# A change to a kernel

A Trainium2 kernel in Tile for eight cores. Each change is traced through the code before it is run; then its result is given, and at the end why.

## The reference

~~~python
import jax, jax.numpy as jnp
from jax import lax
import numpy as np
D_MODEL = 1024
BATCH = 1
SEQ = 1024
DEPTH = 1
D_PLE = 256
GLA_HEADS = 4
GLA_DK = 64
GLA_DV = 128
GLA_KEY = GLA_HEADS * GLA_DK
GLA_VAL = GLA_HEADS * GLA_DV
GLA_GATE_RANK = 16
GLA_GATE_NORM = 16.0
GLA_CHUNK = 64
POOL_WINDOWS = (2, 4, 8, 16)
POOL_GROUPS = len(POOL_WINDOWS)
POOL_WIDTH = D_MODEL - GLA_VAL
POOL_GC = POOL_WIDTH // POOL_GROUPS
D_MIX = GLA_VAL + POOL_WIDTH
D_IN = 2 * GLA_KEY + 2 * GLA_VAL + GLA_GATE_RANK + POOL_WIDTH
D_FF = ((8 * D_MODEL + 3 * 256 - 1) // (3 * 256)) * 256
EPS = 1e-6
kernel_name = "hybrid_gla_multiscale_pool_block"
def rmsnorm(x, g):
    xf = x.astype(jnp.float32)
    y = xf * lax.rsqrt(jnp.mean(xf * xf, axis=-1, keepdims=True) + EPS)
    return (y * g.astype(jnp.float32)).astype(x.dtype)
def gla_chunked(q, k, v, gk):
    B, T, H, DK = q.shape
    DV = v.shape[-1]
    C = GLA_CHUNK
    N = T // C
    def to_chunks(a):
        return a.astype(jnp.float32).reshape(B, N, C, H, a.shape[-1]).transpose(1, 0, 3, 2, 4)
    qc = to_chunks(q) * (DK ** -0.5)
    kc = to_chunks(k)
    vc = to_chunks(v)
    bc = jnp.cumsum(to_chunks(gk), axis=3)
    mask = jnp.tril(jnp.ones((C, C), dtype=bool))[:, :, None]
    def step(S, inp):
        qi, ki, vi, bi = inp
        diff = bi[:, :, :, None, :] - bi[:, :, None, :, :]
        decay = jnp.exp(jnp.where(mask, diff, -jnp.inf))
        attn = jnp.einsum('bhid,bhjd,bhijd->bhij', qi, ki, decay)
        o = jnp.einsum('bhij,bhjv->bhiv', attn, vi) + \
            jnp.einsum('bhid,bhdv->bhiv', qi * jnp.exp(bi), S)
        b_last = bi[:, :, -1, :]
        S = jnp.exp(b_last)[..., None] * S + jnp.einsum(
            'bhjd,bhjv->bhdv', ki * jnp.exp(b_last[:, :, None, :] - bi), vi)
        return S, o
    S0 = jnp.zeros((B, H, DK, DV), jnp.float32)
    _, o = lax.scan(step, S0, (qc, kc, vc, bc))
    return o.transpose(1, 0, 3, 2, 4).reshape(B, T, H, DV)
def multiscale_pool(u, w_pool, pool_scale):
    B, T, _ = u.shape
    uf = u.astype(jnp.float32).reshape(B, T, POOL_GROUPS, POOL_GC)
    cs = jnp.cumsum(uf, axis=1)
    t = jnp.arange(T)
    outs = []
    for gi, w in enumerate(POOL_WINDOWS):
        c = cs[:, :, gi]
        prev = jnp.pad(c, ((0, 0), (w, 0), (0, 0)))[:, :T]
        cnt = jnp.minimum(t + 1, w).astype(jnp.float32)[None, :, None]
        outs.append((c - prev) / cnt - uf[:, :, gi])
    pooled = jnp.stack(outs, axis=2)
    y = jnp.einsum('btgc,gcd->btgd', pooled, w_pool.astype(jnp.float32))
    y = y.reshape(B, T, POOL_WIDTH) * pool_scale.astype(jnp.float32)
    return y.astype(u.dtype)
def setup_float32(seed: int = 0) -> dict:
    key = jax.random.key(0)
    ks = jax.random.split(key, 20)
    f32 = jnp.float32
    def nrm(k, shape, fan_in):
        return jax.random.normal(k, shape, f32) * (fan_in ** -0.5)
    def gain(k, shape):
        return 1.0 + 0.02 * jax.random.normal(k, shape, f32)
    return {
        "x": jax.random.normal(ks[0], (BATCH, SEQ, D_MODEL), f32),
        "p": jax.random.normal(ks[1], (DEPTH, BATCH, SEQ, D_PLE), f32),
        "ln_mix": gain(ks[2], (DEPTH, D_MODEL)),
        "w_in": nrm(ks[3], (DEPTH, D_MODEL, D_IN), D_MODEL),
        "w_gate_lr": nrm(ks[4], (DEPTH, GLA_GATE_RANK, GLA_KEY), GLA_GATE_RANK),
        "b_gate": 0.1 * jax.random.normal(ks[5], (DEPTH, GLA_KEY), f32),
        "gla_norm": gain(ks[6], (DEPTH, GLA_DV)),
        "w_pool": nrm(ks[7], (DEPTH, POOL_GROUPS, POOL_GC, POOL_GC), POOL_GC),
        "pool_scale": gain(ks[8], (DEPTH, POOL_WIDTH)),
        "w_out": nrm(ks[9], (DEPTH, D_MIX, D_MODEL), D_MIX),
        "ln_ffn": gain(ks[10], (DEPTH, D_MODEL)),
        "w_ffn_gate": nrm(ks[11], (DEPTH, D_MODEL, D_FF), D_MODEL),
        "w_ffn_up": nrm(ks[12], (DEPTH, D_MODEL, D_FF), D_MODEL),
        "w_ffn_down": nrm(ks[13], (DEPTH, D_FF, D_MODEL), D_FF),
        "ln_ple": gain(ks[14], (DEPTH, D_MODEL)),
        "w_ple_gate": nrm(ks[15], (DEPTH, D_MODEL, D_MODEL), D_MODEL),
        "w_ple_proj": nrm(ks[16], (DEPTH, D_PLE, D_MODEL), D_PLE),
        "ln_final": gain(ks[17], (D_MODEL,)),
    }
def reference_float32(x, p, ln_mix, w_in, w_gate_lr, b_gate, gla_norm, w_pool, pool_scale,
              w_out, ln_ffn, w_ffn_gate, w_ffn_up, w_ffn_down, ln_ple, w_ple_gate,
              w_ple_proj, ln_final):
    B, T, _ = x.shape
    splits = np.cumsum([GLA_KEY, GLA_KEY, GLA_VAL, GLA_VAL, GLA_GATE_RANK]).tolist()
    h = x
    for i in range(DEPTH):
        a = rmsnorm(h, ln_mix[i])
        z = a @ w_in[i]
        q, k, v, g_out, g_lr, u = jnp.split(z, splits, axis=-1)
        gk = jax.nn.log_sigmoid((g_lr @ w_gate_lr[i] + b_gate[i]).astype(jnp.float32)) / GLA_GATE_NORM
        o = gla_chunked(q.reshape(B, T, GLA_HEADS, GLA_DK),
                        k.reshape(B, T, GLA_HEADS, GLA_DK),
                        v.reshape(B, T, GLA_HEADS, GLA_DV),
                        gk.reshape(B, T, GLA_HEADS, GLA_DK))
        o = rmsnorm(o, gla_norm[i]).reshape(B, T, GLA_VAL).astype(h.dtype)
        o = o * jax.nn.silu(g_out)
        y_pool = multiscale_pool(u, w_pool[i], pool_scale[i])
        mix = jnp.concatenate([o, y_pool], axis=-1) @ w_out[i]
        h = h + mix
        f = rmsnorm(h, ln_ffn[i])
        h = h + (jax.nn.silu(f @ w_ffn_gate[i]) * (f @ w_ffn_up[i])) @ w_ffn_down[i]
        e = rmsnorm(h, ln_ple[i])
        h = h + jax.nn.sigmoid(e @ w_ple_gate[i]) * (p[i].astype(h.dtype) @ w_ple_proj[i])
    return rmsnorm(h, ln_final)
_drawn_inputs = setup_float32
def setup_float32(seed=0):
    import zlib
    import numpy as np
    out = dict(_drawn_inputs(seed))
    spreads = {}
    factors = {'ln_mix': 3.132,
     'b_gate': 3.434,
     'gla_norm': 66.372,
     'pool_scale': 59.291,
     'ln_ffn': 13.971,
     'ln_ple': 200.0,
     'ln_final': 23.755,
     'w_ple_gate': 24.136,
     'p': 8.0,
     'w_ple_proj': 8.0}
    for name, (base, spread) in spreads.items():
        noise = np.random.default_rng([zlib.crc32(name.encode()), seed]).standard_normal(out[name].shape)
        drawn = base * np.exp(spread * noise) if base else spread * noise
        out[name] = __import__('jax').numpy.asarray(drawn.astype(out[name].dtype))
    for name, factor in factors.items():
        out[name] = (out[name] * factor).astype(out[name].dtype)
    return out
def setup_inputs():
    return {k: jnp.asarray(v).astype(jnp.bfloat16) for k, v in setup_float32(0).items()}
def reference(**inputs):
    out = reference_float32(**{k: v.astype(jnp.float32) for k, v in inputs.items()})
    return jax.tree.map(lambda v: v.astype(jnp.bfloat16), out)
~~~

## The kernel

This version passes the check below. Lines that stand in the diff are not repeated here, as marked.

~~~python
import ml_dtypes
import numpy as np
from concourse import bass, mybir
from concourse.libnrt import (
    PhysicalAddress,
# ... lines 6 to 11 stand in the diff
OP = mybir.AluOpType
AF = mybir.ActivationFunctionType
AX = mybir.AxisListType
SYNC = mybir.DependencyInfo(mybir.DependencyClass.Sync, mybir.DependencyReason.DATA)
ALL = ("core_a", "core_b", "hbm")
EPS = 1e-6
WINDOWS = (2, 4, 8, 16)
def input_shard_spec():
    return {
        "x": (None, ALL, None),
        "p": (None, None, ALL, None),
        "w_ffn_gate": (None, None, "hbm"),
        "w_ffn_up": (None, None, "hbm"),
        "w_ffn_down": (None, "hbm", None),
    }
def _shared_constants():
    t = np.arange(128)
    upto = lambda n: (t[:, None] <= n).astype(np.float32)
    tri = (t[:, None] <= t[None, :]).astype(np.float32)
    ref = np.where(t < 64, 31, 95)
# ... lines 32 to 38 stand in the diff
    for core in range(8):
        for g, w in enumerate(WINDOWS):
            for i in range(128):
                cnt = min(core * 128 + i + 1, w)
                for j in range(i - cnt + 1, i + 1):
                    if j >= 0:
                        out[core, j, g * 128 + i] += 1.0 / cnt
                    else:
                        out[core, (core - 1) * 16 + 16 + j, 512 + g * 128 + i] += 1.0 / cnt
                out[core, i, g * 128 + i] -= 1.0
    return out.astype(ml_dtypes.bfloat16)
def _prefix_tables():
    out = np.zeros((8, 128, 72), np.float32)
    for core in range(8):
        for r in range(8):
            for s in range(8):
                out[core, :, r * 8 + s] = float(r < s < core)
# ... lines 56 to 61 stand in the diff
    V, A, G, T = nc.vector, nc.scalar, nc.gpsimd, nc.tensor
    with (
        tc.sbuf_pool(name="sb", bufs=1) as P,
        tc.psum_pool(name="ps", bufs=1) as PS,
    ):
        def sb(name, shape, dt=BF, tag=None):
            return P.tile(shape, dt, name=name, tag=tag or name)
        def mm(name="mm"):
            return PS.tile([128, 512], F32, name=name, tag="mm", bufs=4)
        def acc(name="acc"):
            return PS.tile([128, 512], F32, name=name, tag="acc", bufs=2)
# ... lines 73 to 95 stand in the diff
            for k in range(0, 8, 8 // ks):
# ... lines 97 to 106 stand in the diff
        load_win(0, 256)
        load_win(1552, 2064, 4)
        ptb = sb("ptb", [128, 1024])
        load(ptb[:], nc.inline_tensor(_pool_tables().reshape(1024, -1), name="pool_tbl")[bass.ds(pid * 128, 128)])
# ... lines 111 to 120 stand in the diff
        wg_d = ins["w_ffn_gate"][0].rearrange("(k p) n -> p k n", p=128)
        wu_d = ins["w_ffn_up"][0].rearrange("(k p) n -> p k n", p=128)
# ... lines 123 to 132 stand in the diff
        load(pt[:], ins["p"][0, 0])
        wpp = sb("wpp", [128, 2, 1024])
        load(wpp[:], ins["w_ple_proj"][0].rearrange("(k p) n -> p k n", p=128))
        wpg = sb("wpg", [128, 8, 1024])
        wpg_d = ins["w_ple_gate"][0].rearrange("(k p) n -> p k n", p=128)
        for k in range(8):
            load(wpg[:, k], wpg_d[:, k])
        lnf = sb("lnf", [128, 1024])
# ... lines 141 to 167 stand in the diff
            shared_outs=[t[:] for t in (blast_all, st_all, ut_all, f_recv, d_recv)],
            sems=5,
        ) as cc:
            s_bl, s_st, s_ut, s_f, s_d = cc.sems
            def to_partner(dst, src, sem):
                for arm in tc.SwitchCoreId([ENG.Pool], n=128):
                    d = arm.pa.phys ^ 1
                    pa = PhysicalAddress.from_phys(d)
                    cc.remote_dma_fused([bass.RemoteDMATransfer(
# ... lines 177 to 193 stand in the diff
            ps = mm("glr_ps")
            for k in range(8):
# ... lines 196 to 201 stand in the diff
            V.scalar_tensor_tensor(lg[:], in0=ps[:, 0:256], scalar=r1[:], in1=bg[:], op0=OP.mult, op1=OP.add)
            la = sb("la", [128, 256], F32)
            A.activation(la[:], lg[:], AF.Abs)
            A.activation(la[:], la[:], AF.Exp, scale=-1.0)
# ... lines 206 to 235 stand in the diff
                T.matmul(sps[b:b + 64, (h // 2) * 128:(h // 2) * 128 + 128], lhsT=khat[:, h * 64:h * 64 + 64],
                         rhs=v[:, h * 128:h * 128 + 128], start=True, stop=True)
            st = sb("st", [128, 256])
# ... lines 239 to 273 stand in the diff
                                blast_all[:, :, j].unsqueeze(1).to_broadcast([128, 8, 8]), op=OP.mult)
            wr = sb("wr", [128, 2, 8], F32)
# ... lines 276 to 302 stand in the diff
                T.matmul(yps[:, gs], lhsT=wpool[:, g], rhs=pT[:, gs], start=True, stop=True)
# ... lines 304 to 369 stand in the diff
                    T.matmul(ps[:], lhsT=act[who][:, j], rhs=wd[:, j, n * 512:n * 512 + 512], start=j == 0, stop=j == 10)
                return ps
            d_send = sb("d_send", [128, 1024])
            for n in range(2):
# ... lines 374 to 435 stand in the diff
~~~

## The check

Each version is built for the chip and then run in the instruction-level simulator with its race detector on. The run must end, and the outputs must be finite and agree with the reference within bounds. A version can fail by a data race, a semaphore race, a deadlock, NaN or inf, wrong values, a read of memory that it has not written, or a refusal by the build. The simulator fills memory that was never written with NaN and refuses most reads of bytes that still belong to an earlier tile. Tile gives a tile its slot at its first write; tiles of one tag take their slots in the order in which the code first writes them, while other ready work may be reordered; a deadlock over slots is found when the kernel is built.

## Change 1, to the kernel above

~~~diff
--- before.py
+++ after.py
@@ -6,6 +6,7 @@
     get_dma_mask_from_physical,
     logical_to_physical_core_id,
 )
+from concourse.masks import make_identity
 BF = mybir.dt.bfloat16
 F32 = mybir.dt.float32
 ENG = mybir.EngineType
@@ -32,7 +33,7 @@
     to_ref = (t[:, None] <= ref[None, :]).astype(np.float32)
     q0 = tri - upto(31)
     q1 = np.where(t[None, :] >= 64, tri - upto(95), 0)
-    parts = [np.eye(128), q0, q1, to_ref - tri, 1 - tri, tri, tri]
+    parts = [q0, q1, to_ref - tri, 1 - tri, tri]
     return np.concatenate(parts, 1).astype(ml_dtypes.bfloat16)
 def _pool_tables():
     out = np.zeros((8, 128, 1024), np.float32)
@@ -56,6 +57,9 @@
             out[core, :, 64 + r] = 0.0 if r < core else -1e6
     return out
 def kernel(tc, ins, outs):
+    with tc.manual_schedule(engines={ENG.PE, ENG.Activation, ENG.DVE, ENG.Pool, ENG.SP}):
+        _body(tc, ins, outs)
+def _body(tc, ins, outs):
     nc = tc.nc
     out = outs[0]
     pid = nc.sync.partition_id()
@@ -73,23 +77,29 @@
         def tr(name="tr"):
             return PS.tile([128, 1024], BF, name=name, tag="tr", bufs=2)
         queue = []
-        def load(dst, src, depth=4):
-            i = nc.sync.dma_start(out=dst, in_=src)
-            if len(queue) >= depth:
-                tc.add_manual_dep(i.ins, queue[-depth].name, SYNC, reason="few loads in flight")
-            queue.append(i.ins)
+        def load(dst, src, eng=None, in_flight=1000000):
+            i = (eng or nc.sync).dma_start(out=dst, in_=src)
+            size = 2 * int(np.prod(dst.shape))
+            total = size
+            for old, old_size in reversed(queue):
+                if total + old_size > in_flight:
+                    tc.add_manual_dep(i.ins, old.name, SYNC, reason="few loads in flight")
+                    break
+                total += old_size
+            if eng is None:
+                queue.append((i.ins, size))
+        A.preload_act_table_set("natural_log_exp_and_others")
         xt = sb("xt", [128, 1024])
         load(xt[:], ins["x"][0])
-        con = sb("con", [128, 7 * 128])
-        load(con[:], nc.inline_tensor(_shared_constants(), name="con_tbl")[:])
-        ident, mQ0, mQ1, mK, mS, mI, amask = (con[:, i * 128:(i + 1) * 128] for i in range(7))
         gains = sb("gains", [32, 128])
         V.memset(gains[:], 0.0)
-        load(gains[0:8, :], ins["ln_mix"][0].rearrange("(k p) -> k p", p=128))
-        load(gains[8:16, :], ins["ln_ffn"][0].rearrange("(k p) -> k p", p=128))
-        load(gains[16:24, :], ins["ln_ple"][0].rearrange("(k p) -> k p", p=128))
-        load(gains[24:28, :], ins["pool_scale"][0].rearrange("(k p) -> k p", p=128))
-        load(gains[28:29, :], ins["gla_norm"][0].rearrange("(k p) -> k p", p=128))
+        warm = sb("warm", [128, 512])
+        V.memset(warm[:], 0.0)
+        for name, r0, r1_ in (("ln_mix", 0, 8), ("ln_ffn", 8, 16), ("ln_ple", 16, 24), ("pool_scale", 24, 28), ("gla_norm", 28, 29)):
+            load(gains[r0:r1_, :], ins[name][0].rearrange("(k p) -> k p", p=128), eng=nc.scalar)
+        ident = sb("ident", [128, 128])
+        make_identity(nc, ident[:])
+        ident = ident[:]
         win = sb("win", [128, 8, 2064], tag="bytes_a")
         win_d = ins["w_in"][0].rearrange("(k p) n -> p k n", p=128)
         def load_win(c0, c1, ks=2):
@@ -97,10 +107,14 @@
                 load(win[:, k:k + 8 // ks, c0:c1], win_d[:, k:k + 8 // ks, c0:c1])
         wgl = sb("wgl", [16, 256])
         bg = sb("bg", [128, 256])
+        con = sb("con", [128, 5 * 128])
         load_win(1536, 1552, 1)
         load(wgl[:], ins["w_gate_lr"][0])
         load(bg[:], ins["b_gate"][0].partition_broadcast(128))
         load_win(256, 512)
+        load(con[:], nc.inline_tensor(_shared_constants(), name="con_tbl")[:])
+        mQ0, mQ1, mK, mS, mI = (con[:, i * 128:(i + 1) * 128] for i in range(5))
+        amask = mI
         load_win(512, 1024, 4)
         pre = sb("pre", [128, 72], F32)
         load(pre[:], nc.inline_tensor(_prefix_tables().reshape(1024, -1), name="pre_tbl")[bass.ds(pid * 128, 128)])
@@ -111,10 +125,11 @@
         load_win(1024, 1536, 4)
         wpool = sb("wpool", [128, 4, 128])
         load(wpool[:], ins["w_pool"][0].rearrange("g c d -> c g d"))
-        wout = sb("wout", [128, 8, 1024], tag="bytes_b")
+        wout = [sb("wout%d" % k, [128, 1024], tag="bytes_b%d" % k) for k in range(8)]
         wout_d = ins["w_out"][0].rearrange("(k p) n -> p k n", p=128)
-        for k in (4, 5, 6, 7, 0, 1, 2, 3):
-            load(wout[:, k], wout_d[:, k])
+        KO = (4, 5, 6, 7, 0, 1, 2, 3)
+        for k in KO:
+            load(wout[k][:], wout_d[:, k])
         wg = sb("wg", [128, 8, 1408])
         wu = sb("wu", [128, 8, 1408])
         wd = sb("wd", [128, 11, 1024], tag="bytes_a")
@@ -123,10 +138,9 @@
         wd_d = ins["w_ffn_down"][0].rearrange("(k p) n -> p k n", p=128)
         for b in range(6):
             c0, c1 = b * 256, min(1408, b * 256 + 256)
-            for h in range(2):
-                load(wg[:, 4 * h:4 * h + 4, c0:c1], wg_d[:, 4 * h:4 * h + 4, c0:c1])
-            for h in range(2):
-                load(wu[:, 4 * h:4 * h + 4, c0:c1], wu_d[:, 4 * h:4 * h + 4, c0:c1])
+            for w, w_d in ((wg, wg_d), (wu, wu_d)):
+                for h in range(2):
+                    load(w[:, 4 * h:4 * h + 4, c0:c1], w_d[:, 4 * h:4 * h + 4, c0:c1])
         for k in range(11):
             load(wd[:, k], wd_d[:, k])
         pt = sb("pt", [128, 256])
@@ -141,27 +155,25 @@
         load(lnf[:], ins["ln_final"][:].partition_broadcast(128))
         nhalf = sb("nhalf", [128, 8], F32)
         G.memset(nhalf[:], -0.5)
-        def rstd(ss, n, name, cols=1):
+        def rstd(ms, ms2, name, cols=1):
             r = sb(name, [128, cols], F32)
-            G.tensor_scalar(r[:], ss, 1.0 / n, EPS, op0=OP.mult, op1=OP.add)
+            G.tensor_scalar(r[:], ms, EPS if ms2 is None else ms2, None if ms2 is None else EPS, op0=OP.add,
+                            op1=OP.bypass if ms2 is None else OP.add)
             G.tensor_tensor(r[:], r[:], nhalf[:, 0:cols], op=OP.pow)
             return r
-        def transposed(src, gain, name):
-            ps = tr()
-            for k in range(8):
+        def transposes(ps, src, n, k0=0):
+            for k in range(k0, k0 + n):
                 T.transpose(ps[:, k * 128:(k + 1) * 128], src[:, k * 128:(k + 1) * 128], ident)
-            dst = sb(name, [128, 8, 128])
-            for h in range(2):
-                V.tensor_tensor(
-                    dst[:, 4 * h:4 * h + 4, :],
-                    ps[:, h * 512:h * 512 + 512].rearrange("p (k t) -> p k t", k=4),
-                    gain[:, 4 * h:4 * h + 4].unsqueeze(2).to_broadcast([128, 4, 128]),
-                    op=OP.mult)
-            return dst
+        def evacuate(dst, ps, gain):
+            V.tensor_tensor(
+                dst[:, 0:4, :], ps[:, 0:512].rearrange("p (k t) -> p k t", k=4),
+                gain[:, 0:4].unsqueeze(2).to_broadcast([128, 4, 128]), op=OP.mult)
+            for k in range(4, 8):
+                A.activation(dst[:, k], ps[:, k * 128:k * 128 + 128], AF.Copy, scale=gain[:, k:k + 1])
         blast_all = sb("blast_all", [128, 8, 2], F32)
         st_all = sb("st_all", [128, 8, 256])
         ut_all = sb("ut_all", [128, 512])
-        f_recv = sb("f_recv", [128, 8, 128])
+        f_recv = sb("f_recv", [128, 1026])
         d_recv = sb("d_recv", [128, 1024])
         with tc.collective(
             replica_groups=[list(range(8))],
@@ -177,17 +189,23 @@
                         dma_engine_mask=get_dma_mask_from_physical(arm.pa.phys, d), srcs=[src],
                         dsts=[bass.Dst(dst, rid=pa.rid, pnc=pa.pnc, write_sem=sem.sem)])])
                 cc.wait_inc(sem, 16, acquire=[dst])
+            wps = mm("wps")
+            for i in range(7):
+                T.matmul(wps[:], lhsT=warm[:, 0:128], rhs=warm[:], start=True, stop=True)
             gps = tr("gps")
             T.transpose(gps[:, 0:32], gains[:], ident[0:32, 0:32])
             gn = sb("gn", [128, 32], F32)
             V.tensor_copy(gn[:], gps[:, 0:32])
+            xps = tr("xps")
+            transposes(xps, xt, 8)
+            xT = sb("xT", [128, 8, 128])
+            evacuate(xT, xps, gn[:, 0:8])
             sq = sb("sq", [128, 1024])
             ss1 = sb("ss1", [128, 1], F32)
-            A.activation(sq[:], xt[:], AF.Square, accum_out=ss1[:])
-            r1 = rstd(ss1[:], 1024, "r1")
+            A.activation(sq[:], xt[:], AF.Square, scale=1.0 / 32, accum_out=ss1[:])
+            r1 = rstd(ss1[:], None, "r1")
             r1q = sb("r1q", [128, 1], F32)
             G.tensor_scalar(r1q[:], r1[:], 0.125, None, op0=OP.mult)
-            xT = transposed(xt, gn[:, 0:8], "xT")
             def project(ps, c0, c1):
                 for k in range(8):
                     T.matmul(ps, lhsT=xT[:, k], rhs=win[:, k, c0:c1], start=k == 0, stop=k == 7)
@@ -196,6 +214,8 @@
                 T.matmul(ps[0:16, 0:128], lhsT=win[:, k, 1536:1552], rhs=xT[:, k], start=k == 0, stop=k == 7)
             glr = sb("glr", [16, 128])
             V.tensor_copy(glr[:], ps[0:16, 0:128])
+            kps = acc("kps")
+            project(kps[:, 0:256], 256, 512)
             ps = mm("lg_ps")
             T.matmul(ps[:, 0:256], lhsT=glr[:], rhs=wgl[:], start=True, stop=True)
             lg = sb("lg", [128, 256], F32)
@@ -206,30 +226,37 @@
             A.activation(la[:], la[:], AF.Ln, bias=1.0)
             gk = sb("gk", [128, 256])
             V.scalar_tensor_tensor(gk[:], in0=lg[:], scalar=0.0, in1=la[:], op0=OP.min, op1=OP.subtract)
+            ones = sb("ones", [128, 1])
+            V.memset(ones[:], 1.0)
             cks = mm("cks")
             T.matmul(cks[:, 0:256], lhsT=mS, rhs=gk[:], start=True, stop=True)
             T.matmul(cks[:, 256:512], lhsT=mK, rhs=gk[:], start=True, stop=True)
-            eks = sb("eks", [128, 512], F32)
-            A.activation(eks[:], cks[:], AF.Exp, scale=1.0 / 16)
-            ones = sb("ones", [128, 1])
-            V.memset(ones[:], 1.0)
             bps = mm("bps")
             for j in range(2):
                 T.matmul(bps[:, j:j + 1], lhsT=gk[:, j * 128:(j + 1) * 128], rhs=ones[:], start=True, stop=True)
+            cq = mm("cq")
+            T.matmul(cq[:, 0:256], lhsT=mQ0, rhs=gk[:], start=True, stop=True)
+            T.matmul(cq[:, 256:512], lhsT=mQ1, rhs=gk[:], start=True, stop=True)
+            ci = mm("ci")
+            T.matmul(ci[:, 0:256], lhsT=mI, rhs=gk[:], start=True, stop=True)
+            eks = sb("eks", [128, 512], F32)
+            A.activation(eks[:], cks[:], AF.Exp, scale=1.0 / 16)
             blast = sb("blast", [128, 2], F32)
             V.tensor_copy(blast[:], bps[:, 0:2])
             inc = cc.remote_dma_broadcast_einops(blast_all[:], blast[:], remote_sem=s_bl, repeat="R p f -> S p R f")
             cc.wait_inc(s_bl, inc, acquire=[blast_all[:]])
-            kps = mm("kps")
-            project(kps[:, 0:256], 256, 512)
             khat = sb("khat", [128, 256])
             V.scalar_tensor_tensor(khat[:], in0=kps[:, 0:256], scalar=r1[:], in1=eks[:, 0:256], op0=OP.mult, op1=OP.mult)
             ktil = sb("ktil", [128, 256])
             V.scalar_tensor_tensor(ktil[:], in0=kps[:, 0:256], scalar=r1[:], in1=eks[:, 256:512], op0=OP.mult, op1=OP.mult)
-            vps = mm("vps")
+            eq = sb("eq", [128, 768], F32)
+            A.activation(eq[:, 0:512], cq[:], AF.Exp, scale=1.0 / 16)
+            A.activation(eq[:, 512:768], ci[:, 0:256], AF.Exp, scale=1.0 / 16)
+            vps = acc("vps")
             project(vps[:], 512, 1024)
             v = sb("v", [128, 512])
-            A.activation(v[:], vps[:], AF.Copy, scale=r1[:])
+            A.activation(v[:, 0:256], vps[:, 0:256], AF.Copy, scale=r1[:])
+            V.tensor_scalar(v[:, 256:512], vps[:, 256:512], r1[:], None, op0=OP.mult)
             sps = mm("sps")
             for h in range(4):
                 b = (h % 2) * 64
@@ -239,35 +266,18 @@
             V.tensor_copy(st[:], sps[:, 0:256])
             inc = cc.remote_dma_broadcast_einops(st_all[:], st[:], remote_sem=s_st, repeat="R p f -> S p R f")
             cc.wait_inc(s_st, inc, acquire=[st_all[:]])
-            cq = mm("cq")
-            T.matmul(cq[:, 0:256], lhsT=mQ0, rhs=gk[:], start=True, stop=True)
-            T.matmul(cq[:, 256:512], lhsT=mQ1, rhs=gk[:], start=True, stop=True)
-            eq = sb("eq", [128, 768], F32)
-            A.activation(eq[:, 0:512], cq[:], AF.Exp, scale=1.0 / 16)
-            ci = mm("ci")
-            T.matmul(ci[:, 0:256], lhsT=mI, rhs=gk[:], start=True, stop=True)
-            A.activation(eq[:, 512:768], ci[:, 0:256], AF.Exp, scale=1.0 / 16)
-            qps = mm("qps")
+            qps = acc("qps")
             project(qps[:, 0:256], 0, 256)
             q3 = sb("q3", [128, 3, 256])
-            for n in range(3):
+            for n in (2, 0, 1):
                 V.scalar_tensor_tensor(q3[:, n], in0=qps[:, 0:256], scalar=r1q[:], in1=eq[:, n * 256:n * 256 + 256],
                                        op0=OP.mult, op1=OP.mult)
             qk = tr("qk")
-            for n, src in enumerate((ktil[:, 0:128], ktil[:, 128:256], *(q3[:, n, j * 128:j * 128 + 128] for n in range(3) for j in range(2)))):
+            for n, src in enumerate((ktil[:, 0:128], ktil[:, 128:256], *(q3[:, n, j * 128:j * 128 + 128] for n in (2, 0, 1) for j in range(2)))):
                 T.transpose(qk[:, n * 128:n * 128 + 128], src, ident)
             qkT = sb("qkT", [128, 8, 128])
             V.tensor_copy(qkT[:, 0:4], qk[:, 0:512].rearrange("p (n t) -> p n t", n=4))
             A.copy(qkT[:, 4:8], qk[:, 512:1024].rearrange("p (n t) -> p n t", n=4))
-            at = sb("at", [128, 4, 128])
-            for par in range(2):
-                aps = mm("aps")
-                b = par * 64
-                for j in range(2):
-                    T.matmul(aps[0:64, j * 128:j * 128 + 128], lhsT=qkT[b:b + 64, j, 0:64], rhs=qkT[b:b + 64, 2 + j, :], start=True, stop=True)
-                    T.matmul(aps[64:128, j * 128:j * 128 + 128], lhsT=qkT[b:b + 64, j, 64:128], rhs=qkT[b:b + 64, 4 + j, :], start=True, stop=True)
-                V.tensor_tensor(at[:, 2 * par:2 * par + 2, :], aps[:, 0:256].rearrange("p (j t) -> p j t", j=2),
-                                amask.unsqueeze(1).to_broadcast([128, 2, 128]), op=OP.mult)
             dsum = sb("dsum", [128, 2, 8, 8], F32)
             for j in range(2):
                 V.tensor_tensor(dsum[:, j], pre[:, 0:64].rearrange("p (r s) -> p r s", r=8),
@@ -276,27 +286,52 @@
             V.tensor_reduce(wr[:], dsum[:], axis=AX.X, op=OP.add)
             V.tensor_tensor(wr[:], wr[:], pre[:, 64:72].unsqueeze(1).to_broadcast([128, 2, 8]), op=OP.add)
             A.activation(wr[:], wr[:], AF.Exp, scale=1.0 / 16)
+            A.preload_act_table_set("silu_and_others")
+            at = sb("at", [128, 4, 128])
+            for par in range(2):
+                aps = mm("aps")
+                b = par * 64
+                for j in range(2):
+                    T.matmul(aps[0:64, j * 128:j * 128 + 128], lhsT=qkT[b:b + 64, j, 0:64], rhs=qkT[b:b + 64, 4 + j, :], start=True, stop=True)
+                    T.matmul(aps[64:128, j * 128:j * 128 + 128], lhsT=qkT[b:b + 64, j, 64:128], rhs=qkT[b:b + 64, 6 + j, :], start=True, stop=True)
+                V.tensor_tensor(at[:, 2 * par:2 * par + 2, :], aps[:, 0:256].rearrange("p (j t) -> p j t", j=2),
+                                amask.unsqueeze(1).to_broadcast([128, 2, 128]), op=OP.mult)
             qw = sb("qw", [128, 2, 8, 128])
             for j in range(2):
                 for r in range(8):
-                    V.tensor_scalar(qw[:, j, r], qkT[:, 6 + j], wr[:, j, r:r + 1], None, op0=OP.mult)
-            ups = mm("ups")
+                    (G if r >= 6 else V).tensor_scalar(qw[:, j, r], qkT[:, 2 + j], wr[:, j, r:r + 1], None, op0=OP.mult)
+            ups = acc("ups")
             project(ups[:], 1552, 2064)
             u = sb("u", [128, 512])
             A.activation(u[:], ups[:], AF.Copy, scale=r1[:])
             inc = cc.remote_dma_broadcast_einops(ut_all[:], u[112:128, :], remote_sem=s_ut, repeat="R p f -> S (R p) f")
             cc.wait_inc(s_ut, inc, acquire=[ut_all[:]])
-            gps2 = mm("gps2")
-            project(gps2[:], 1024, 1536)
-            sg = sb("sg", [128, 512], F32)
-            A.activation(sg[:], gps2[:], AF.Silu, scale=r1[:])
+            opss = []
+            for par in range(2):
+                ops = mm("ops")
+                opss.append(ops)
+                for j in range(2):
+                    h = 2 * j + par
+                    T.matmul(ops[:, j * 128:j * 128 + 128], lhsT=at[:, 2 * par + j, :], rhs=v[:, h * 128:h * 128 + 128], start=True, stop=False)
+                    b = par * 64
+                    for r in range(8):
+                        T.matmul(ops[:, j * 128:j * 128 + 128], lhsT=qw[b:b + 64, j, r], rhs=st_all[b:b + 64, r, j * 128:j * 128 + 128], start=False, stop=r == 7)
+            ssq = sb("ssq", [128, 4], F32)
+            for h in range(4):
+                A.activation(sq[:, h * 128:h * 128 + 128], opss[h % 2][:, (h // 2) * 128:(h // 2) * 128 + 128], AF.Square,
+                             scale=128 ** -0.5, accum_out=ssq[:, h:h + 1])
+            ro = rstd(ssq[:], None, "ro", 4)
             pps = mm("pps")
             for g in range(4):
                 gs = slice(g * 128, g * 128 + 128)
                 T.matmul(pps[:, gs], lhsT=u[:, gs], rhs=ptb[:, gs], start=True, stop=False)
                 T.matmul(pps[:, gs], lhsT=ut_all[:, gs], rhs=ptb[:, 512 + g * 128:640 + g * 128], start=False, stop=True)
             pT = sb("pT", [128, 512])
-            A.copy(pT[:], pps[:])
+            V.tensor_copy(pT[:], pps[:])
+            gps2 = acc("gps2")
+            project(gps2[:], 1024, 1536)
+            sg = sb("sg", [128, 512], F32)
+            A.activation(sg[:], gps2[:], AF.Silu, scale=r1[:])
             yps = mm("yps")
             for g in range(4):
                 gs = slice(g * 128, g * 128 + 128)
@@ -304,66 +339,79 @@
             mixT = sb("mixT", [128, 8, 128])
             V.tensor_tensor(mixT[:, 4:8], yps[:].rearrange("p (g t) -> p g t", g=4),
                             gn[:, 24:28].unsqueeze(2).to_broadcast([128, 4, 128]), op=OP.mult)
-            ssq = sb("ssq", [128, 4], F32)
             og = sb("og", [128, 4, 128])
-            opss = []
-            for par in range(2):
-                ops = mm("ops")
-                opss.append(ops)
-                b = par * 64
-                for j in range(2):
-                    h = 2 * j + par
-                    o = ops[:, j * 128:j * 128 + 128]
-                    T.matmul(o, lhsT=at[:, 2 * par + j, :], rhs=v[:, h * 128:h * 128 + 128], start=True, stop=False)
-                    for r in range(8):
-                        T.matmul(o, lhsT=qw[b:b + 64, j, r], rhs=st_all[b:b + 64, r, j * 128:j * 128 + 128], start=False, stop=r == 7)
-                    A.activation(sq[:, h * 128:h * 128 + 128], o, AF.Square, accum_out=ssq[:, h:h + 1])
-            ro = rstd(ssq[:], 128, "ro", 4)
             for h in range(4):
                 V.scalar_tensor_tensor(og[:, h], in0=opss[h % 2][:, (h // 2) * 128:(h // 2) * 128 + 128], scalar=ro[:, h:h + 1],
                                        in1=sg[:, h * 128:h * 128 + 128], op0=OP.mult, op1=OP.mult)
+            hps = [acc("hps") for n in range(2)]
+            for n in range(2):
+                T.matmul(hps[n][:], lhsT=ident, rhs=xt[:, n * 512:n * 512 + 512], start=True, stop=False)
             ot = tr("ot")
             for h in range(4):
                 T.transpose(ot[:, h * 128:h * 128 + 128], og[:, h], ident)
             V.tensor_scalar(mixT[:, 0:4], ot[:, 0:512].rearrange("p (h t) -> p h t", h=4), gn[:, 28:29], None, op0=OP.mult)
+            for k in KO:
+                for n in range(2):
+                    T.matmul(hps[n][:], lhsT=mixT[:, k], rhs=wout[k][:, n * 512:n * 512 + 512], start=False, stop=k == 3)
+            hb = sb("hb", [128, 1024])
+            V.tensor_copy(hb[:, 0:512], hps[0][:])
+            A.copy(hb[:, 512:1024], hps[1][:])
+            fps = tr("fps")
+            transposes(fps, hb, 8)
+            fT = sb("fT", [128, 1026])
+            fTv = fT[:, 0:1024].rearrange("p (k t) -> p k t", k=8)
+            evacuate(fTv, fps, gn[:, 8:16])
+            ss2 = sb("ss2", [128, 2], F32)
+            for n in range(2):
+                A.activation(sq[:, n * 512:n * 512 + 512], hps[n][:], AF.Square, scale=1.0 / 32, accum_out=ss2[:, n:n + 1])
+            r2 = rstd(ss2[:, 0:1], ss2[:, 1:2], "r2")
             h1 = sb("h1", [128, 1024], F32)
-            ss2 = sb("ss2", [128, 2], F32)
-            for n in range(2):
-                cs = slice(n * 512, n * 512 + 512)
-                ps = acc()
-                for i, k in enumerate((4, 5, 6, 7, 0, 1, 2, 3)):
-                    T.matmul(ps[:], lhsT=mixT[:, k], rhs=wout[:, k, cs], start=i == 0, stop=i == 7)
-                V.tensor_tensor(h1[:, cs], ps[:], xt[:, cs], op=OP.add)
-                A.activation(sq[:, cs], h1[:, cs], AF.Square, accum_out=ss2[:, n:n + 1])
-            ss2s = sb("ss2s", [128, 1], F32)
-            G.tensor_tensor(ss2s[:], ss2[:, 0:1], ss2[:, 1:2], op=OP.add)
-            r2 = rstd(ss2s[:], 1024, "r2")
-            f = sb("f", [128, 1024])
-            A.activation(f[:, 0:512], h1[:, 0:512], AF.Copy, scale=r2[:])
-            V.tensor_scalar(f[:, 512:1024], h1[:, 512:1024], r2[:], None, op0=OP.mult)
-            fT = transposed(f, gn[:, 8:16], "fT")
+            G.tensor_copy(fT[:, 1024:1026].bitcast(F32), r2[:])
             to_partner(f_recv[:], fT[:], s_f)
+            for n in range(2):
+                V.tensor_copy(h1[:, n * 512:n * 512 + 512], hps[n][:])
+            onesf = sb("onesf", [128, 128], F32)
+            G.memset(onesf[:], 1.0)
+            def factor_row(r, name):
+                dg = sb(name + "_diag", [128, 128], F32)
+                V.tensor_scalar(dg[:], ident, r, None, op0=OP.mult)
+                ps = mm("row_ps")
+                T.matmul(ps[:, 0:128], lhsT=onesf[:], rhs=dg[:], start=True, stop=True)
+                row = sb(name, [128, 128], F32)
+                V.tensor_copy(row[:], ps[:, 0:128])
+                return row
             act = {"own": sb("act_own", [128, 11, 128]), "par": sb("act_par", [128, 11, 128])}
-            fin = {"own": fT, "par": f_recv}
-            def gate_up(who, j):
+            fin = {"own": fTv, "par": f_recv[:, 0:1024].rearrange("p (k t) -> p k t", k=8)}
+            row = {}
+            def gate_up_mm(who, j):
                 ps = mm("gu")
                 js = slice(j * 128, j * 128 + 128)
                 for w, c in ((wg, 0), (wu, 128)):
                     for k in range(8):
                         T.matmul(ps[:, c:c + 128], lhsT=w[:, k, js], rhs=fin[who][:, k], start=k == 0, stop=k == 7)
-                sl = P.tile([128, 128], BF, name="sl", tag="sl", bufs=3)
-                A.activation(sl[:], ps[:, 0:128], AF.Silu)
-                V.tensor_tensor(act[who][:, j], ps[:, 128:256], sl[:], op=OP.mult)
-            for j in range(5):
+                return ps
+            def gate_up_act(who, j, ps):
+                gu = P.tile([128, 2, 128], F32, name="gu_s", tag="gu_s", bufs=3)
+                V.tensor_tensor(gu[:], ps[:, 0:256].rearrange("p (c t) -> p c t", c=2),
+                                row[who][:].unsqueeze(1).to_broadcast([128, 2, 128]), op=OP.mult)
+                sl = P.tile([128, 128], F32, name="sl", tag="sl", bufs=3)
+                A.activation(sl[:], gu[:, 0], AF.Silu)
+                V.tensor_tensor(act[who][:, j], gu[:, 1], sl[:], op=OP.mult)
+            def gate_up(who, j):
+                gate_up_act(who, j, gate_up_mm(who, j))
+            first = [gate_up_mm("own", j) for j in range(3)]
+            row["own"] = factor_row(r2[:], "row_own")
+            for j in range(3):
+                gate_up_act("own", j, first[j])
+            for j in range(3, 5):
                 gate_up("own", j)
+            row["par"] = factor_row(f_recv[:, 1024:1026].bitcast(F32), "row_par")
             for j in range(5):
                 gate_up("par", j)
             for j in range(5, 11):
+                gate_up("par", j)
                 gate_up("own", j)
-                gate_up("par", j)
-            gat = sb("gat", [128, 8, 1024], tag="bytes_b")
-            for r in range(8):
-                G.memset(gat[:, r], 0.0)
+            gat = [sb("gat%d" % r, [128, 1024], tag="bytes_b%d" % r) for r in range(8)]
             def down(who, n):
                 ps = acc()
                 for j in range(11):
@@ -374,62 +422,65 @@
                 ps = down("par", n)
                 (V.tensor_copy if n else A.copy)(d_send[:, n * 512:n * 512 + 512], ps[:])
             to_partner(d_recv[:], d_send[:], s_d)
+            for r in range(8):
+                V.memset(gat[r][:], 0.0)
+            dps = [down("own", n) for n in range(2)]
+            V.tensor_tensor(h1[:], h1[:], d_recv[:], op=OP.add)
             pp_ps = tr("pp_ps")
-            for k in range(2):
-                T.transpose(pp_ps[:, k * 128:k * 128 + 128], pt[:, k * 128:k * 128 + 128], ident)
+            transposes(pp_ps, pt, 2)
             ptT = sb("ptT", [128, 2, 128])
             V.tensor_copy(ptT[:], pp_ps[:, 0:256].rearrange("p (k t) -> p k t", k=2))
             pph = sb("pph", [128, 1024], F32)
+            h2b = sb("h2b", [128, 1024])
+            for n in range(2):
+                V.tensor_tensor(h2b[:, n * 512:n * 512 + 512], dps[n][:], h1[:, n * 512:n * 512 + 512], op=OP.add)
             for n in range(2):
                 ps = mm("pp")
                 for k in range(2):
                     T.matmul(ps[:], lhsT=ptT[:, k], rhs=wpp[:, k, n * 512:n * 512 + 512], start=k == 0, stop=k == 1)
                 A.activation(pph[:, n * 512:n * 512 + 512], ps[:], AF.Copy, scale=0.5)
+            eps_ = tr("eps")
+            transposes(eps_, h2b, 8)
+            eT = sb("eT", [128, 8, 128])
+            evacuate(eT, eps_, gn[:, 16:24])
             h2 = sb("h2", [128, 1024], F32)
-            h2b = sb("h2b", [128, 1024])
             ss3 = sb("ss3", [128, 2], F32)
-            dps = [down("own", n) for n in range(2)]
-            V.tensor_tensor(h1[:], h1[:], d_recv[:], op=OP.add)
-            for n in range(2):
-                cs = slice(n * 512, n * 512 + 512)
-                V.tensor_tensor(h2[:, cs], dps[n][:], h1[:, cs], op=OP.add)
-                A.copy(h2b[:, cs], h2[:, cs])
-                A.activation(sq[:, cs], h2[:, cs], AF.Square, accum_out=ss3[:, n:n + 1])
-            eT = transposed(h2b, gn[:, 16:24], "eT")
-            ss3s = sb("ss3s", [128, 1], F32)
-            G.tensor_tensor(ss3s[:], ss3[:, 0:1], ss3[:, 1:2], op=OP.add)
-            r3 = rstd(ss3s[:], 1024, "r3")
+            for n in range(2):
+                V.tensor_tensor(h2[:, n * 512:n * 512 + 512], dps[n][:], h1[:, n * 512:n * 512 + 512], op=OP.add)
+                A.activation(sq[:, n * 512:n * 512 + 512], h2[:, n * 512:n * 512 + 512], AF.Square, scale=1.0 / 32, accum_out=ss3[:, n:n + 1])
+            r3 = rstd(ss3[:, 0:1], ss3[:, 1:2], "r3")
             r3h = sb("r3h", [128, 1], F32)
             G.tensor_scalar(r3h[:], r3[:], 0.5, None, op0=OP.mult)
-            base = sb("base", [128, 1024], F32)
-            V.tensor_tensor(base[:], h2[:], pph[:], op=OP.add)
             th = sb("th", [128, 1024], F32)
-            ss4 = sb("ss4", [128, 2], F32)
-            for n in range(2):
-                cs = slice(n * 512, n * 512 + 512)
-                ps = acc()
+            ss4 = sb("ss4", [128, 4], F32)
+            for n in range(4):
+                cs = slice(n * 256, n * 256 + 256)
+                ps = mm("lo")
                 for k in range(8):
-                    T.matmul(ps[:], lhsT=eT[:, k], rhs=wpg[:, k, cs], start=k == 0, stop=k == 7)
-                A.activation(th[:, cs], ps[:], AF.Tanh, scale=r3h[:])
-                V.tensor_tensor(th[:, cs], th[:, cs], pph[:, cs], op=OP.mult)
-                V.tensor_tensor(th[:, cs], th[:, cs], base[:, cs], op=OP.add)
-                A.activation(sq[:, cs], th[:, cs], AF.Square, accum_out=ss4[:, n:n + 1])
-            ss4s = sb("ss4s", [128, 1], F32)
-            G.tensor_tensor(ss4s[:], ss4[:, 0:1], ss4[:, 1:2], op=OP.add)
-            r4 = rstd(ss4s[:], 1024, "r4")
+                    T.matmul(ps[:, 0:256], lhsT=eT[:, k], rhs=wpg[:, k, cs], start=k == 0, stop=k == 7)
+                A.activation(th[:, cs], ps[:, 0:256], AF.Tanh, scale=r3h[:])
+                V.scalar_tensor_tensor(th[:, cs], in0=th[:, cs], scalar=1.0, in1=pph[:, cs], op0=OP.add, op1=OP.mult)
+                V.tensor_tensor(th[:, cs], th[:, cs], h2[:, cs], op=OP.add)
+                A.activation(sq[:, cs], th[:, cs], AF.Square, scale=1.0 / 32, accum_out=ss4[:, n:n + 1])
+                V.tensor_tensor(th[:, cs], th[:, cs], lnf[:, cs], op=OP.mult)
+            ss4a = sb("ss4a", [128, 1], F32)
+            G.tensor_tensor(ss4a[:], ss4[:, 0:1], ss4[:, 1:2], op=OP.add)
+            G.tensor_tensor(ss4a[:], ss4a[:], ss4[:, 2:3], op=OP.add)
+            r4 = rstd(ss4a[:], ss4[:, 3:4], "r4")
             y = sb("y", [128, 1024])
-            for n in range(2):
-                cs = slice(n * 512, n * 512 + 512)
-                V.scalar_tensor_tensor(y[:, cs], in0=th[:, cs], scalar=r4[:], in1=lnf[:, cs], op0=OP.mult, op1=OP.mult)
-        with tc.collective(replica_groups=[list(range(8))], shared_outs=[gat[:]], sems=1, stream="out") as cc:
-            (s_o,) = cc.sems
+            V.tensor_scalar(y[:, 0:640], th[:, 0:640], r4[:], None, op0=OP.mult)
+            A.activation(y[:, 640:1024], th[:, 640:1024], AF.Copy, scale=r4[:])
+        with tc.collective(replica_groups=[list(range(8))], shared_outs=[g[:] for g in gat], sems=8, stream="out") as cc:
             for arm in tc.SwitchCoreId([ENG.Pool], n=256):
+                first_core = arm.logical - arm.logical % 8
+                phys = [logical_to_physical_core_id(first_core + r, arm.node_id_4, trn_type="TRN2") for r in range(8)]
                 r = arm.logical % 8
-                d = logical_to_physical_core_id(arm.logical - r, arm.node_id_4, trn_type="TRN2")
-                pa = PhysicalAddress.from_phys(d)
+                pa = PhysicalAddress.from_phys(phys[0])
                 cc.remote_dma_fused([bass.RemoteDMATransfer(
-                    dma_engine_mask=get_dma_mask_from_physical(arm.pa.phys, d), srcs=[y[:]],
-                    dsts=[bass.Dst(gat[:, r], rid=pa.rid, pnc=pa.pnc, write_sem=s_o.sem)])])
+                    dma_engine_mask=get_dma_mask_from_physical(arm.pa.phys, phys[0]), srcs=[y[:]],
+                    dsts=[bass.Dst(gat[r][:], rid=pa.rid, pnc=pa.pnc, write_sem=cc.sems[r].sem)])])
                 if r == 0:
-                    cc.wait_inc(s_o, 4 * 16 + 4 * 8, acquire=[gat[:]])
-        nc.sync.dma_start(out=out[0].rearrange("(r p) f -> p r f", p=128), in_=gat[:])
+                    for s in range(8):
+                        cc.wait_inc(cc.sems[s], bin(get_dma_mask_from_physical(phys[s], phys[0])).count("1"), acquire=[gat[s][:]])
+        for r in range(8):
+            nc.sync.dma_start(out=out[0, r * 128:r * 128 + 128, :], in_=gat[r][:])
~~~

### Trace

1. The diff, hunk by hunk.
- Import `make_identity`. The constant table loses the eye and one `tri` (7 blocks become 5).
- `kernel` wraps `_body` in `tc.manual_schedule` for five engines.
- `load` throttles by bytes. Gains load on the scalar queue. `warm` and `ident` are new.
- `con` moves later, with `amask = mI`.
- `wout` and `gat` become eight tiles each, tags `bytes_b0..7`.
- `rstd` takes means. `transposes` and `evacuate` replace `transposed`. `f_recv` becomes [128,1026].
- Warm-up matmuls go to `wps`. `kps`, `vps`, `qps`, `ups`, `gps2` move from tag `mm` to `acc`.
- `q3` order becomes (2,0,1). Part of `qw` goes to Pool.
- The `ops` group moves earlier. The residual is added by an identity matmul into `hps`.
- The FFN input is unnormalised, with r2 appended and applied as a row. The tail is reworked. The gather has 8 semaphores.

2. Constants. Parts are now `[q0, q1, to_ref - tri, 1 - tri, tri]`, unpacked to `mQ0, mQ1, mK, mS, mI`. Both old last blocks were `tri`, so `amask = mI` has the same values. `ident` is written on chip before its first reader in the code.

3. Does the byte throttle create a cycle? `load` adds a dependency only on an `old` entry already in `queue`, so edges point backwards. The first `win` pieces printed elsewhere in the diff are 128·4·256·2 = 262144 bytes or less per load of that width, so several fit under 1000000. No cycle comes from here.

4. SP in program order: `wd` shares `bytes_a` with `win`, so its load stalls SP until the last `project` (`gps2`). Behind it stand `pt`, `wpp`, `wpg`, `lnf`, all used in the tail. `con`, `pre`, `ptb`, `wpool`, `wout`, `wg` and `wu` are queued before. No reader of `win` therefore waits for a load behind `wd`.

5. PSUM tags, 4 + 2 + 2 = 8 banks. In `mm` order: `wps`, `glr_ps`, `lg_ps`, `cks`, then `bps` (needs `wps`, which has no reader after its matmuls), `cq` (needs `glr`), `ci` (needs `lg`), `sps` (needs `eks`). Next are `aps` twice (freed by `blast`, `eq`), `ops` twice (freed by `eq`, `st`), `pps` and `yps` (freed by the two `at` products). The three first `gu` tiles and `row_ps` take the slots of `ops0`, `ops1`, `pps` and `yps`. Each release stands earlier in its engine's order than anything needing the new tile. The fourth own `gu` tile comes after `gate_up_act("own", 0..2)`.

6. `acc`: `kps`, `vps`, `qps` (after `khat`, `ktil`), `ups` (after `v`), `gps2` (after `q3`), `hps0` (after `u`), `hps1` (after `sg`). The partner `down` pair needs `hps` read by `Square` and the `h1` copies, both earlier. The own pair needs the `d_send` copies, printed before it. `tr` runs `gps`, `xps`, `qk`, `ot`, `fps`, `pp_ps`, `eps_`, each two behind a finished read. This closes the slot deadlock question.

7. Cross-engine waits in fixed order. Pool sends `blast`, waits, sends `st`, waits, does `qw` for r = 6, 7, sends `u`, waits, then `ro`, r2, the copy into `fT`, the `f` exchange, then `onesf`. `row_own` on PE waits for `onesf`, hence for the partner's `f`. The partner sends its own `f` before its wait, and that send needs only `hb`, `fT`, r2. No ring of waits across cores. The `d` exchange has the same shape, and V's `h1 + d_recv` follows the local `d_send` copies.

8. Is `q3` mapped rightly? Sources after `ktil` are n = 2, 0, 1, so `qkT` 2,3 hold n = 2, 4,5 hold n = 0, 6,7 hold n = 1. `aps` uses `4 + j` and `6 + j`; `qw` uses `2 + j`. The old uses were n = 0, n = 1, n = 2 in those roles, so they agree.

9. Accumulation groups. The Trainium skill's PSUM page says a `first_mm` clears the whole bank's bits on its quadrants. In `ops`, j = 0 runs its start and all eight r before j = 1 starts, so the clear harms nothing. `hps[0]` and `hps[1]` are separate tiles and banks; `start` sits on the identity matmul and `stop=k == 3` on the last of `KO`. The sum is x + mix.

10. Norms. `Square` with scale 1/32 sums to the mean over 1024; 128 ** -0.5 does it over 128. `rstd` adds `ms2` and `EPS`, then pow -0.5. For r4, `ss4a` holds columns 0, 1, 2 and column 3 comes as `ms2`: all four, once each.

11. FFN factor. `factor_row` computes sum over p of 1·ident[p,t]·r[p] = r[t] on every partition. `gu` is [hidden, token], so multiplying both halves along t restores normalised inputs before `Silu`. The partner's r arrives in columns 1024:1026, byte offset 2048, one aligned fp32, written by `G.tensor_copy` before `to_partner` sends all of `fT`. All 1026 columns are written.

12. Tail. (tanh + 1)·pph + h2 with pph = pp/2 equals sigmoid times pp plus h2. `Square` reads `th` before the `lnf` multiply. `y` covers 0:640 and 640:1024.

13. Bank conflicts: V and A both read `vps`, `xps`, `hps`. The hardware would raise a collision on simultaneous reads of one bank and quadrant, as the PSUM page says, but the framework serialises two engines within one tensor. Pool operands (`qw`, `r`, `fT`) are all SBUF.

14. Space. Additions: `warm` 1024, `ident` 256, `hb` 2048, rows, diagonals and `onesf` 2560, `gu_s` 3072, `sl` +768, about 9.7 KB. Removed: `base` 4096, `f` 2048, `con` 512. Is the total near the limit? Adding the large tiles (win 33024, wg and wu 45056, wout and wpg 32768, the rest near 96000) stays below about 212,800 bytes. That leaves a few KiB.

15. Gather. The old wait was 4·16 + 4·8 on one semaphore, one increment per engine of each mask. Now sender r uses `cc.sems[r]` and core 0 waits for the popcount of the mask for the same (`phys[s]`, `phys[0]`), acquiring `gat[s]`. Each output DMA reads its own `gat[r]`. All eight are zeroed by V after the last `wout` read and before the collective, so no core reads unwritten bytes.

16. Remaining doubt: whether `"silu_and_others"` is an accepted set name and `op1=OP.bypass` with a None scalar is accepted; the Trainium skill does not list that set. Neither shows a fault on the printed lines. The riskiest new access is the partner's r2 read as fp32 from `f_recv`, closed by the copy before `to_partner` and `cc.wait_inc(sem, 16, acquire=[dst])`. The forecast is a pass.

Verdict before the run: it passes the check (chance of passing: 76 in 100).

### Result

The version produced NaN or inf.

~~~text
concourse.bass_interp.WorkerFailure: Worker process crashed during simulation: 5 (exit code 1), 8 (exit code 1)
Worker 5 raised bass_rust.NonfiniteError: fT_536 has 1 nan elements, 0.0007614522417153996%
(The other workers' errors are in this exception's `raised`, and on stderr.)
~~~

## Trying a fix

Worker 5's line names `fT_536` with 1 NaN element at 0.00076145 per cent, which is 1 in 128·1026 = 131328 bf16 elements. The changed line `G.tensor_copy(fT[:, 1024:1026].bitcast(F32), r2[:])` stores raw fp32 bits in two bf16 columns. The low half is arbitrary mantissa bits; when its bf16 exponent field is all ones, about 1 pattern in 256, it reads as NaN or inf although r2 is finite. With 128 rows a core, a hit is likely somewhere. `to_partner` then sends `fT[:]` as bf16. The two columns must hold finite bf16 values yet keep r2's precision: the rounded value and the rounding remainder. Splitting at the writer cures every bf16 view; the fp32 read of `f_recv`, the only other such bitcast, must rejoin them.

~~~diff
--- before.py
+++ after.py
@@ -367,5 +367,6 @@
             r2 = rstd(ss2[:, 0:1], ss2[:, 1:2], "r2")
             h1 = sb("h1", [128, 1024], F32)
-            G.tensor_copy(fT[:, 1024:1026].bitcast(F32), r2[:])
+            G.tensor_copy(fT[:, 1024:1025], r2[:])
+            G.tensor_scalar(fT[:, 1025:1026], fT[:, 1024:1025], r2[:], None, op0=OP.subtract)
             to_partner(f_recv[:], fT[:], s_f)
             for n in range(2):
@@ -406,5 +407,7 @@
             for j in range(3, 5):
                 gate_up("own", j)
-            row["par"] = factor_row(f_recv[:, 1024:1026].bitcast(F32), "row_par")
+            r2p = sb("r2p", [128, 1], F32)
+            V.tensor_tensor(r2p[:], f_recv[:, 1024:1025], f_recv[:, 1025:1026], op=OP.subtract)
+            row["par"] = factor_row(r2p[:], "row_par")
             for j in range(5):
                 gate_up("par", j)
~~~

Column 1024 holds bf16(r2) and column 1025 holds that minus r2, both finite; their difference in fp32 restores r2 to about 16 bits, far inside bf16 output error. The message keeps its shape, and `r2p` adds one small tile. The Pool subtraction uses the operand dtypes of the existing `qw` line. V reads `f_recv` where it already did, so no wait moves. The remaining risk is an unrelated fault later in the tail or the gather. Chance of passing: 83 in 100.

The patched version passed the check.

The run bears out that the raw fp32 word in the bf16 columns was the fault; it does not tell which access raised the NaN. The patch only quiets the check, since a plain copy would have carried the raw word unchanged and the matmuls read only the first 1024 columns. It keeps the exchange of r2 beside `fT`, giving up the fp32 word's exact bits for a rounded pair. Both hunks were tested only together, and the patched version was not run on a chip. The printed lines show no further `.bitcast(F32)` to mend.

## Why change 1 failed

The deciding rule comes from the stated check, which lists "NaN or inf" as a failure, and from the message, which counts `fT` in bf16 elements: bits are judged by the dtype in which they are read. Before the change `fT` held only rounded, scaled activations, and r2 stayed in its own F32 tile.

On a chip only the checker objects: source and destination are both bf16, the transfer is a plain copy, and `.bitcast(F32)` would restore the same word.

The trace in hindsight. Step 11 stopped short. Its facts hold, but it closed the new columns with "one aligned fp32, written by `G.tensor_copy` before `to_partner` sends all of `fT`". It tested alignment, coverage and order, but never the value of each half as a bf16 element. Step 16 did pick these bytes as the riskiest access, but closed them with ordering lines that say nothing of values.

Step 7 is also false where Pool "waits" and where `row_own` depends on the partner's `f` through `onesf`: `cc.wait_inc` by default executes nothing and holds no engine; later accesses to the acquired buffers wait. Step 14 estimated "the rest near 96000" and so did not establish its sum in bytes.

To carry over. When a change packs fp32 words through `.bitcast` into a bf16 tile that is later read as bf16, check whether the low half of a word can be a NaN or infinity pattern, since this simulator judges elements by dtype.
